# A change to a kernel

A Trainium2 kernel in raw Bass. Each change is traced through the code before it is run; then its result is given, and at the end why.

## The inputs

From the reference program:

~~~python
D_MODEL = 1024
BATCH = 1
SEQ = 128
DEPTH = 2
DEC_BATCH = 1
DEC_SEQ = 512
PAST_LEN = 128
GRID_W = 64
HEAD_DIM = 64
A_HEADS = 6
A_KV = 2
A_GRP = A_HEADS // A_KV
C_HEADS = 6
C_KV = 2
C_GRP = C_HEADS // C_KV
B_GROUPS = 4
B_GROUP_CH = 64
B_WIDTH = B_GROUPS * B_GROUP_CH
A_Q = A_HEADS * HEAD_DIM
A_KVW = A_KV * HEAD_DIM
C_Q = C_HEADS * HEAD_DIM
C_KVW = C_KV * HEAD_DIM
N_BRANCH = 3
WINDOW = 128
BLOCK = 128
CHUNK = 128
N_EXPERTS = 16
EXPERT_FF = 1024
CAP_FACTOR = 2
ROPE_THETA = 10000.0
ROPE_FREQS = HEAD_DIM // 4
EPS = 1e-6
SPLIT_SIZES = (A_Q, A_KVW, A_KVW, B_WIDTH, B_WIDTH, C_Q, C_KVW, C_KVW, N_BRANCH * D_MODEL)
SPLIT_IDX = tuple(int(i) for i in np.cumsum(SPLIT_SIZES)[:-1])
IN_WIDTH = sum(SPLIT_SIZES)
kernel_name = 'hybrid_diffusion_prefix_step'
_drawn_inputs = setup_inputs
def setup_inputs(seed: int = 0) -> dict:
    key = jax.random.key(seed)
    ks = iter(jax.random.split(key, 40))
    def nrm(shape, scale=1.0):
        return jax.random.normal(next(ks), shape, jnp.float32) * scale
    def gain(shape):
        return 1.0 + nrm(shape, 0.02)
    D, E, F = D_MODEL, N_EXPERTS, EXPERT_FF
    return {
        'x_prompt': nrm((BATCH, SEQ, D)),
        'x_sample': nrm((DEC_BATCH, DEC_SEQ, D)),
        'cache_a_k': nrm((DEC_BATCH, DEPTH, PAST_LEN, A_KV, HEAD_DIM)),
        'cache_a_v': nrm((DEC_BATCH, DEPTH, PAST_LEN, A_KV, HEAD_DIM)),
        'cache_c_k': nrm((DEC_BATCH, DEPTH, PAST_LEN, C_KV, HEAD_DIM)),
        'cache_c_v': nrm((DEC_BATCH, DEPTH, PAST_LEN, C_KV, HEAD_DIM)),
        'c': nrm((DEC_BATCH, D)),
        'c_ctx': nrm((D,)),
        'norm1_g': gain((DEPTH, D)),
        'w_mod': nrm((DEPTH, D, 6 * D), 0.5 * D ** -0.5),
        'b_mod': nrm((DEPTH, 6 * D), 0.01),
        'w_in': nrm((DEPTH, D, IN_WIDTH), D ** -0.5),
        'a_q_norm': gain((DEPTH, HEAD_DIM)),
        'a_k_norm': gain((DEPTH, HEAD_DIM)),
        'a_sink': nrm((DEPTH, A_HEADS), 0.5),
        'b_v_norm': gain((DEPTH, B_WIDTH)),
        'b_ws': nrm((DEPTH, B_GROUPS, CHUNK, CHUNK), CHUNK ** -0.5),
        'b_bs': gain((DEPTH, B_GROUPS, CHUNK)),
        'c_q_norm': gain((DEPTH, HEAD_DIM)),
        'c_k_norm': gain((DEPTH, HEAD_DIM)),
        'w_a_o': nrm((DEPTH, A_Q, D), A_Q ** -0.5),
        'w_b_o': nrm((DEPTH, B_WIDTH, D), B_WIDTH ** -0.5),
        'w_c_o': nrm((DEPTH, C_Q, D), C_Q ** -0.5),
        'w_out': nrm((DEPTH, D, D), D ** -0.5),
        'norm2_g': gain((DEPTH, D)),
        'w_router': nrm((DEPTH, D, E), D ** -0.5),
        'b_router': nrm((DEPTH, E), 0.01),
        'w_gate': nrm((DEPTH, E, D, F), D ** -0.5),
        'w_up': nrm((DEPTH, E, D, F), D ** -0.5),
        'w_down': nrm((DEPTH, E, F, D), F ** -0.5),
    }
def setup_inputs(seed=0):
    import zlib
    import numpy as np
    out = dict(_drawn_inputs(seed))
    spreads = {}
    factors = {'cache_a_k': 5.161,
     'cache_a_v': 4.39,
     'cache_c_k': 7.808,
     'cache_c_v': 7.114,
     'norm1_g': 2.931,
     'b_mod': 3.751,
     'a_q_norm': 8.0,
     'a_k_norm': 2.729,
     'a_sink': 8.0,
     'b_v_norm': 8.0,
     'b_bs': 8.0,
     'c_q_norm': 8.0,
     'c_k_norm': 2.906,
     'norm2_g': 6.106,
     'b_router': 8.0}
    for name, (base, spread) in spreads.items():
        noise = np.random.default_rng([zlib.crc32(name.encode()), seed]).standard_normal(out[name].shape)
        drawn = base * np.exp(spread * noise) if base else spread * noise
        out[name] = jnp.asarray(drawn.astype(out[name].dtype))
    for name, factor in factors.items():
        out[name] = (out[name] * factor).astype(out[name].dtype)
    return out
~~~

## The kernel

This version passes the check below. Parts that the changes do not touch are left out, as marked.

~~~python
from contextlib import ExitStack
import concourse.bass as bass
from concourse import mybir
D = 1024
KB = D // 128
NS = 4
NT = NS + 1
N = 128 * NT
DEPTH = 2
HD = 64
E = 16
CS, CP = 64, 16
CT = CS + CP
UB = 4
UNITS_E = 12 * E
AHEAD = 3
ERING = 5
FFC = 6
EPS = 1e-6
SCALE = HD ** -0.5
PARTS = [("gate", 0), ("up", 0)] + [p for e in range(E - 1) for p in (("gate", e + 1), ("down", e), ("up", e + 1))] + \
    [("down", E - 1)]
PART_NO = {p: i for i, p in enumerate(PARTS)}
TURNS_E = [("x", 0)] + [t for p in PARTS for t in ({"gate": [("x", 1)] if p[1] == 0 else [("h", p[1] - 1)],
                                                   "down": [("x", p[1] + 2)] if p[1] + 2 < E else [],
                                                   "up": []}[p[0]])] + [("h", E - 1)]
TURN_E = {t: i for i, t in enumerate(TURNS_E)}
TE = len(TURNS_E)
TURN_AT = {PART_NO[("gate", 0)]: ("x", 1)}
TURN_AT |= {PART_NO[("gate", e + 1)]: ("h", e) for e in range(E - 1)}
TURN_AT |= {PART_NO[("down", e)]: ("x", e + 2) for e in range(E - 2)}
QU, GV, WO = 7, 12, 4
WU = QU + GV + WO
NK = (2, 3, 3)
MC, MR = 8, 16
MODS = MC + MR
UNITS = 16
def unit(u):
    p, kv = divmod(u, 2)
    bi, item = divmod(p, 4)
    return 1 - bi, kv, item, 3 if item == 3 else 4, [4] if item == 3 else [0, 1, 2, 3, 5]
def span(u, b):
    br, kv, item, nt, blocks = unit(u)
    if item == 3 or br == 1 or b == 5:
        return 0, nt
    return max(b - 1, 0), min(b + 2, NS)
def score_steps(u):
    br, kv, item, nt, blocks = unit(u)
    return 1 if item == 3 else (5 if br else 4)
def weave(main, fill):
    out, k = [], 0
    for i, m in enumerate(main):
        out.append(m)
        while k < len(fill) and (k + 1) * len(main) <= (i + 1) * len(fill):
            out += fill[k]
            k += 1
    return out + [t for f in fill[k:] for t in f]
def attention(units):
    def first(u):
        return [("qt", u)] + [("s", u, i) for i in range(score_steps(u))]
    def second(u):
        blocks = unit(u)[4]
        out = []
        for i in range(len(blocks) + 1):
            if i < len(blocks):
                out.append(("st", u, blocks[i]))
            if i:
                out.append(("pv", u, blocks[i - 1]))
        return out
    out, late = first(units[0]) + [("mt", units[0])], []
    for i, u in enumerate(units):
        more = i + 1 < len(units)
        nxt = first(units[i + 1]) if more else []
        own = second(u)
        k = max(len(own) - 3, 1)
        out += weave(own[:k], [[t] for t in late + nxt]) + own[k:-1]
        if more:
            out.append(("mt", units[i + 1]))
        out += [own[-1], ("nm", u)]
        late = [("nt", u // 2)] if u % 2 else []
    return out + late
def steps(l):
    mods = [(l, j) for j in range(MC, MODS)] + ([(l + 1, j) for j in range(MC)] if l + 1 < DEPTH else [])
    pending = []
    def mod():
        if pending:
            return [("ms", *pending.pop())]
        if mods:
            pending.append(mods.pop(0))
            return [("mp", *pending[0])]
        return []
    def part(wu, *parts):
        return [("w", wu, i) for i in parts] if wu < WU else []
    s = []
    if l:
        s += part(0, 0, 1, 2, 3) + part(1, 0, 1, 2, 3)
    s += [("x", 0), ("x", 1), ("x", 2)]
    if l == 0:
        s += [("cond",), ("sq", 0), ("sq", 1)]
        for j in range(MC):
            s.append(("mp", l, j))
            if j:
                s.append(("ms", l, j - 1))
        s += [("ms", l, MC - 1)] + part(0, 0, 1, 2, 3)
    else:
        for i in range(8):
            s += mod()
        s += [("sq", 0), ("sq", 1)]
    s.append(("ht", 0))
    for t in range(NT):
        if t + 3 < NT:
            s.append(("x", t + 3))
        if t + 2 < NT:
            s.append(("sq", t + 2))
        if t + 1 < NT:
            s.append(("ht", t + 1))
        s.append(("q", 0, t))
        if l == 0 and t:
            s += part(1, t - 1)
    s.append(("tab",))
    for t in range(NT):
        s.append(("q", 1, t))
        s.append(("ns", 1, t))
        if t in (1, 3):
            s += mod()
        if t:
            s += part(2, t - 1)
    s += [("nr", 1), ("ws",)]
    for u in (2, 3):
        for t in range(NT):
            s.append(("q", u, t))
            if t < 4:
                s += mod()
            if t:
                s += part(u + 1, t - 1)
            if u == 2:
                s.append(("na", 1, t))
            if u == 3 and t in (1, 3):
                s.append(("kt", 1, t // 2))
# ... lines 140 to 219 left out
STEPS = [steps(l) for l in range(DEPTH)]
ALL = [(l, *s) for l in range(DEPTH) for s in STEPS[l]]
def number(kinds):
    return {k: i for i, k in enumerate(k for k in ALL if k[1] in kinds)}
FG = number(("mp", "ms", "q", "g", "p", "o"))
def emptied_by_act(k):
    return k[1] in ("mp", "g") or k[1] == "q" and k[3] % 2 == 0
FA = {k: i for i, k in enumerate(k for k in FG if emptied_by_act(k))}
FD = {k: i for i, k in enumerate(k for k in FG if not emptied_by_act(k))}
FG_AT = list(FG)
TN = number(("ws", "kt", "qt", "mt", "nt", "sv", "ob"))
TN_AT = list(TN)
TA = {k: i for i, k in enumerate(k for k in TN if k[1] != "sv")}
TD = {k: i for i, k in enumerate(k for k in TN if k[1] in ("kt", "qt", "nt", "sv", "ob"))}
SN = number(("s",))
STN = number(("st",))
PVN = number(("pv",))
MO = number(("mp",))
MS_ROW = {k: i for i, k in enumerate(k for k in ALL if k[1] == "ms" and k[3] >= MC)}
GN = number(("g",))
PN = number(("p",))
MDN = number(("md",))
NSN = number(("ns",))
ON = number(("o",))
WN = number(("w",))
RN = number(("sq", "nr", "bn", "x1"))
def w_last(l, wu):
    if wu < QU:
        return FG[l, "q", wu, NT - 1]
    if wu < QU + GV:
        return FG[l, "g", wu - QU, 1, 1]
    return FG[l, "o", wu - QU - GV, NT - 1]
def w_slot(l, wu):
    return 2 if wu == WU - 1 else (l * (WU - 1) + wu) % 2
def w_before(l, wu):
    if wu == WU - 1:
        return FG[l, "p", GV - 1, 1, 1]
    if wu >= 2:
        return w_last(l, wu - 2)
    return w_last(l - 1, WU - 3 + wu) if l else None
def q_cols(u):
    return [("c", 0), ("c", 256), ("b", 256), ("b", 0), ("v", 0), ("a", 0), ("a", 256)][u]
EARLY = 5
def early(k):
    return k[0] == 0 and k[1] == "mp" and k[2] == 0 and k[3] < MC
MSLOT = [k for k in MO if not early(k)]
MSN = {k: i for i, k in enumerate(MSLOT)}
E_SLOT_N = [len(range(s, E * FFC, ERING)) for s in range(ERING)]
def w_part(k):
    return k[1] == "w" and k[3] == 0
def released(k):
    l, kind = k[:2]
    first = FG[0, "mp", 0, MC - 1 - EARLY] if l == 0 else -1
    if kind == "w":
        b = w_before(l, k[2])
        return first if b is None or l and k[2] < 2 else b
    if kind == "mp":
        if early(k):
            return FG[0, "mp", 0, k[3] - EARLY] if k[3] >= EARLY else -1
        return FG[MSLOT[MSN[k] - 1]] if MSN[k] else first
    if kind == "wo":
        return FG[l, "p", k[2] - 2, 1, 1] if k[2] >= 2 else first
    return FG[l, "q", 0, NT - 1]
LOADS = [sorted([k for k in ALL if k[0] == l and (k[1] in ("mp", "wo") or w_part(k))] + [(l, "vgain")], key=released)
         for l in range(DEPTH)]
def build(nc, A, outs, scratch):
    f32 = mybir.dt.float32
    f32r = mybir.dt.float32r
    u32 = mybir.dt.uint32
    ALU = mybir.AluOpType
    ACT = mybir.ActivationFunctionType
    AX = mybir.AxisListType
    y_prompt, y_sample, new_a_k, new_a_v, new_c_k, new_c_v = outs
    xs_d, xn_d, g_d, graw_d = scratch
    ctx = ExitStack()
    with ctx:
        def sem(name):
            return ctx.enter_context(nc.semaphore(name))
        end = [(nc.sbuf_base + 31) // 32 * 32]
        def place(name, at, shape, dt=f32):
            t = nc.alloc_sbuf_tensor_at(name, shape, dt, offset=int(at))
            return t
        def small(name, shape, dt=f32):
            n = 4
            for d in shape[1:]:
                n *= d
            at = end[0]
            end[0] += (n + 31) // 32 * 32
            return place(name, at, shape, dt)
        ident = small("ident", [128, 128])
        identr = small("identr", [128, 128], f32r)
        maskr = small("maskr", [128, 2, 128], f32r)
        ckraw = small("ckraw", [128, 2, 128])
        condP = small("condP", [128, KB, 32])
        sel = small("sel", [128, 2])
# ... lines 315 to 341 left out
        K = 1024
# ... lines 343 to 361 left out
        WR = [place(f"WR{i}", w_at[i], [128, KB, 256]) for i in range(3)]
        WL = [place(f"WL{i}", w_at[i], [128, KB, 256], f32r) for i in range(3)]
        WH = [place(f"WH{i}", (z_hi, z_hi + 8 * K, z_yc + 8 * K)[i], [128, KB, 256], f32r) for i in range(3)]
        MW = place("MW", z_ring + 16 * K, [128, KB, 256])
        MWE = place("MWE", z_ht, [128, EARLY, KB, 256])
        WOR = place("WOR", z_wo, [128, 2, 3, 256])
        WOL = place("WOL", z_wo, [128, 2, 3, 256], f32r)
        WOH = place("WOH", z_wo + 6 * K, [128, 2, 3, 256], f32r)
        HTH = place("HTH", z_ht, [128, KB, N], f32r)
        HTL = place("HTL", z_ht + 20 * K, [128, KB, N], f32r)
        MG = place("MG", z_mg, [128, KB, N])
        YB = place("YB", z_mg, [128, NT, 512])
        TB = place("TB", z_mg + 10 * K, [128, 2, 4, NT, HD])
        SQA = place("SQA", z_mg, [128, 2, 512])
        TMA = place("TMA", z_gs + 2560, [128, 512])
        YC = place("YC", z_yc, [128, NT, 512])
        YA = place("YA", z_ya, [128, NT, 512])
        OBH = place("OBH", z_ob, [128, 2, N], f32r)
        OBL = place("OBL", z_ob + 5 * K, [128, 2, N], f32r)
        OCH = place("OCH", z_oc, [128, 3, N], f32r)
        OCL = place("OCL", z_oc + 7680, [128, 3, N], f32r)
        OAH = place("OAH", z_yc, [128, 3, N], f32r)
        OAL = place("OAL", z_yc + 7680, [128, 3, N], f32r)
        VS = place("VS", z_vs, [128, 2, NT + 1, 2, HD + 1])
# ... lines 386 to 389 left out
        P = place("P", z_p, [128, 3, 512])
        NP = place("NP", z_np, [128, NS, 128])
        MX = place("MX", z_mt, [128, 2, NS, 66], f32r)
        GS = place("GS", z_gs, [128, 2, 320])
        GT = place("GT", z_gs + 2560, [128, 320])
        XS = [place(f"XS{i}", z_oc + 4 * K * i, [128, D]) for i in range(3)]
        XN = [place(f"XN{i}", z_oc + 12 * K + 4 * K * i, [128, D]) for i in range(2)]
        HM = [place(f"HM{i}", (z_oc + 20 * K, z_qs)[i], [128, D]) for i in range(2)]
        SQC = place("SQC", z_p, [128, 2, 512])
        TMC = place("TMC", z_p + 4 * K, [128, 512])
        JUNK = place("JUNK", z_p, [128, D])
        ROPE = place("ROPE", z_ks, [128, 2, NT, HD])
        GAIN = place("GAIN", z_ks + 2560, [128, 4, HD])
        WSR = place("WSR", z_ks + 4 * K, [128, 4, 128])
        WST = place("WST", z_oc + 8 * K, [128, 4, 128])
        VGAIN = place("VGAIN", z_oc + 10 * K, [128, 256])
        SQB = place("SQB", z_oc + 3 * K, [128, NT * 256])
# ... lines 407 to 409 left out
        MTH = place("MTH", z_oc, [128, KB, N], f32r)
        MTL = place("MTL", z_oc + 20 * K, [128, KB, N], f32r)
# ... lines 412 to 415 left out
        XM = [place(f"XM{i}", z_ht + 20 * K + 4 * K * i, [128, D]) for i in range(2)]
        JUNK2 = place("JUNK2", z_ht + 28 * K, [128, D])
        G1 = place("G1", z_ht + 32 * K, [128, 2, D])
        UPD = place("UPD", z_wo, [128, 2, 256])
        M2 = place("M2", z_mg, [128, 2, 2, D])
        z_r = z_yc + 12 * K
        aff = place("aff", z_r, [128, NT, E])
        slots = place("slots", z_r + 512, [E, 2, CT])
        topv = place("topv", z_r + 1536, [48, CS])
        rmax = place("rmax", z_r + 1792, [128, NT])
        rsum = place("rsum", z_r + 1856, [128, NT])
        rrec = place("rrec", z_r + 1920, [128, NT])
        affT = place("affT", z_r + 2 * K, [48, 512])
        affT2 = place("affT2", z_r + 4 * K, [48, 512])
        e_at = [z_mg + 16 * K, z_ring, z_ring + 16 * K, z_ring + 32 * K, z_mg]
        ER = [place(f"ER{i}", e_at[i], [128, 4, D]) for i in range(ERING)]
        z_m = z_ring + 48 * K
        w_hi = place("w_hi", z_oc, [128, UB, 2, D], f32r)
        w_lo = place("w_lo", z_oc + 32 * K, [128, UB, 2, D], f32r)
        xT = place("xT", z_m, [128, 2, 2, KB, CT], f32r)
        hT = place("hT", z_m + 10 * K, [128, 2, KB, CT], f32r)
        xg = place("xg", z_m + 15 * K, [CT, 2, D])
        hh = place("hh", z_m + 23 * K, [CT, D])
        sil = place("sil", z_m + 27 * K, [CT, D])
        osc = place("osc", z_m + 31 * K, [CT, 2, D])
        g2bc = place("g2bc", z_m + 39 * K, [CT, D])
        assert z_m + 43 * K <= z_mg and z_oc + 64 * K <= z_end + 2048
        ps = ctx.enter_context(nc.psum_tensor("ps", [128, 8, 512], f32))
        w_in = [sem(f"w_in{i}") for i in range(3)]
        m_in = sem("m_in")
        early_in = [sem(f"early_in{i}") for i in range(EARLY)]
        wo_in = [sem(f"wo_in{i}") for i in range(2)]
        e_in = [sem(f"e_in{i}") for i in range(ERING)]
        x_in = [sem(f"x_in{i}") for i in range(3)]
        cond_in = sem("cond_in")
        col_in = sem("col_in")
        par_in = sem("par_in")
        PARS = 11
        const_ready = sem("const_ready")
        cond_silu = sem("cond_silu")
        cond_done = sem("cond_done")
        cond_ready = sem("cond_ready")
        fg_done = sem("fg_done")
        f_act = sem("f_act")
        f_dve = sem("f_dve")
        t_done = sem("t_done")
        t_act = sem("t_act")
        t_dve = sem("t_dve")
        row_saved = sem("row_saved")
        mod_ready = sem("mod_ready")
        sq_done = sem("sq_done")
        xn_ready = sem("xn_ready")
        hq_done = sem("hq_done")
        hq_free = [sem(f"hq_free{i}") for i in range(2)]
        ht_hi = sem("ht_hi")
        ht_lo = sem("ht_lo")
        w_high = sem("w_high")
        w_low = sem("w_low")
        wo_high = sem("wo_high")
        wo_low = sem("wo_low")
        nsq_done = sem("nsq_done")
        nred = sem("nred")
        rs_ready = sem("rs_ready")
        st4_ready = sem("st4_ready")
        y_ready = sem("y_ready")
        ws_ready = sem("ws_ready")
        gelu_done = sem("gelu_done")
        v_ready = sem("v_ready")
        s_done = sem("s_done")
        s_red = sem("s_red")
        mx_ready = sem("mx_ready")
# ... lines 487 to 528 left out
        ADDED = [0, 16 * E, 16 * E + 32 * E]
        def rows_in(l, t):
            if l:
                return xs_d[128 * t:128 * t + 128]
            return A["x_sample"][0, 128 * t:128 * t + 128] if t < NS else A["x_prompt"][0]
        def rows_out(l, t):
            if l < DEPTH - 1:
                return xs_d[128 * t:128 * t + 128]
            return y_sample[0, 128 * t:128 * t + 128] if t < NS else y_prompt[0]
        def w_filled(eng, l, wu):
            n = l + 1 if wu == WU - 1 else (l * (WU - 1) + wu) // 2 + 1
            eng.wait_ge(w_in[w_slot(l, wu)], 16 * n)
        def w_free(eng, l, wu):
            b = w_before(l, wu)
            if b is not None:
                eng.wait_ge(fg_done, b + 1)
        def raw_of(n):
            m = n // 2
            return m % ERING, m // ERING, ER[m % ERING][:, 2 * (n % 2):2 * (n % 2) + 2]
        def pair(v):
            return ("B", "C", "A")[v // 4]
        def turned_out(tok, low):
            if tok[0] == "ob":
                o, i = (OBH, OBL)[low], tok[1]
                if i < 2:
                    return o[:, i, 0:512], ps[:, 5]
                return o[:, 0:2, 512:640], ps[:, 5, 0:256].rearrange("p (g n) -> p g n", g=2)
            bi, item = divmod(tok[1], 4)
            o = ((OCH, OCL), (OAH, OAL))[bi][low]
            if item < 3:
                return o[:, item, 0:512], ps[:, 5]
            return o[:, 0:3, 512:640], ps[:, 5, 0:384].rearrange("p (g n) -> p g n", g=3)
        block = ctx.enter_context(nc.Block())
        @block.sync
        def _(sp):
            sp.dma_start(condrow[0:KB], A["c"][0].rearrange("(k p) -> k p", p=128)).then_inc(cond_in, 16)
            sp.dma_start(condrow[KB:2 * KB], A["c_ctx"].rearrange("(k p) -> k p", p=128)).then_inc(cond_in, 16)
            for l in range(DEPTH):
                def load(k):
                    if k[1] == "mp":
                        _, _, lm, j = k
                        src = A["w_mod"][lm, j].rearrange("p (k n) -> p k n", k=KB)
                        if early(k):
                            if j >= EARLY:
                                sp.wait_ge(fg_done, FG[0, "mp", 0, j - EARLY] + 1)
                            sp.dma_start(MWE[:, j % EARLY], src).then_inc(early_in[j % EARLY], 16)
                        else:
                            n = MSN[k]
                            if n:
                                sp.wait_ge(fg_done, FG[MSLOT[n - 1]] + 1)
                            sp.dma_start(MW[:, :, :], src).then_inc(m_in, 16)
                    elif k[1] == "w":
                        wu = k[2]
                        w_free(sp, l, wu)
                        if l and wu < 2:
                            sp.wait_ge(lo_ready, l * UNITS_E)
                        sp.dma_start(WR[w_slot(l, wu)][:, :, :],
                                     A["w_in_out"][l, wu].rearrange("p (k n) -> p k n", k=KB)
                                     ).then_inc(w_in[w_slot(l, wu)], 16)
                    elif k[1] == "vgain":
                        sp.wait_ge(hq_done, l * 4 * NT + 2 * NT)
                        par(VGAIN[:, :], A["b_v_norm"][l:l + 1].to_broadcast([128, 256]))
                    else:
                        v = k[2]
                        nk = NK[v // 4]
                        if v >= 2:
                            sp.wait_ge(fg_done, FG[l, "p", v - 2, 1, 1] + 1)
                        elif l:
                            sp.wait_ge(added, ADDED[l])
                        sp.dma_start(WOR[:, v % 2, 0:nk], A[f"w_o_{pair(v).lower()}"][l, v % 4].rearrange(
                            "p (k n) -> p k n", k=nk)).then_inc(wo_in[v % 2], 16)
                def par(dst, src):
                    sp.dma_start(dst, src).then_inc(par_in, 16)
                ahead = 2 if l else 0
                for k in LOADS[l][:ahead]:
                    load(k)
                if l:
                    sp.wait_ge(added, ADDED[l])
                if l == 0:
                    for k in LOADS[l][:EARLY]:
                        load(k)
                    ahead = EARLY
                    for d in range(DEPTH):
                        sp.dma_start(bcol[:, d], A["b_col"][d]).then_inc(col_in, 16)
                        sp.dma_start(ncol[:, d], A["n_col"][d]).then_inc(col_in, 16)
                par(ROPE[:, :, :, :], A["rope"])
                par(GAIN.rearrange("p a d -> p (a d)"), A["qk_gain"][l:l + 1].to_broadcast([128, 4 * HD]))
                par(WSR[:, :, :], A["b_ws"][l].rearrange("g p q -> p g q"))
                par(sink[:, :], A["a_sink"][l:l + 1].to_broadcast([128, 6]))
                par(brt[:, :], A["b_router"][l:l + 1].to_broadcast([128, E]))
                par(bs[:, :], A["b_bs"][l])
                par(ckraw[:, :, :], A["cache_k"][l])
                par(wr[:, :, :], A["w_router"][l].rearrange("(k p) n -> p k n", p=128))
                for br in range(2):
                    par(VS[:, br, NT, :, 0:HD], A["cache_v"][l, :, br].rearrange("p (v d) -> p v d", v=2))
                for k in LOADS[l][ahead:]:
                    load(k)
                for m in range(E * FFC):
                    if m == 0:
                        sp.wait_ge(fg_done, w_last(l, WU - 1) + 1)
                        sp.wait_ge(md_lo, (l + 1) * KB)
                    if m == 3:
                        sp.wait_ge(x_ready, (l + 1) * WO * NT)
                    if m == 4:
                        sp.wait_ge(xm_ready, (l + 1) * NT)
                    if m >= ERING:
                        sp.wait_ge(lo_ready, l * UNITS_E + 2 * (m - ERING) + 2)
                    p, e = PARTS[m // 2]
                    w = A[f"w_{p}"]
                    sp.dma_start(ER[m % ERING][:, :, :], w[l, e, m % 2].rearrange("p (k n) -> p k n", k=4)
                                 ).then_inc(e_in[m % ERING], 16)
        @block.gpsimd
        def _(pool):
# ... lines 642 to 650 left out
            for l in range(DEPTH):
                for tok in STEPS[l]:
                    kind = tok[0]
                    key = (l, *tok)
                    if kind == "ms" and tok[2] >= MC:
                        pool.wait_ge(f_dve, FD[key] + 1)
                        c = 256 * (tok[2] - MC)
                        pool.dma_start(graw_d[:, c:c + 256], rowb[:, :]).then_inc(row_saved, 16)
                    elif kind == "kv":
# ... lines 660 to 686 left out
                    elif kind == "g1":
                        pool.wait_ge(g_saved, 32 * (l + 1))
                        pool.wait_ge(fg_done, FG[l, "g", GV - 1, 1, 1] + 1)
                        for s in range(2):
                            pool.dma_start(G1[:, s], g_d[s, 0:1].to_broadcast([128, D])).then_inc(g1_in, 16)
                        pool.wait_ge(md_lo, KB * (l + 1))
                        for a in range(2):
                            for s in range(2):
                                pool.dma_start(M2[:, a, s], g_d[s, 1 + a:2 + a].to_broadcast([128, D])
                                               ).then_inc(m2_in, 16)
                    elif kind == "h2":
# ... lines 698 to 705 left out
                pool.sem_inc(moe_init, 1)
                pool.dma_start(g2bc[0:CS], g_d[0, 3:4, :].to_broadcast([CS, D])).then_inc(g2_in, 16)
                pool.dma_start(g2bc[CS:CT], g_d[1, 3:4, :].to_broadcast([CP, D])).then_inc(g2_in, 16)
                for n in range(AHEAD):
                    pool.wait_ge(hi_ready, l * UNITS_E + n + 1)
# ... lines 711 to 713 left out
                def gather(e):
                    if e >= 2:
                        pool.wait_ge(te_done, l * 2 * TE + 2 * TURN_E["x", e - 2] + 2)
                    pool.indirect_dma_start(xg[:, e % 2], None, xn_d,
                                            bass.IndirectOffsetOnAxis(ap=idxs[:, e:e + 1], axis=0)
                                            ).then_inc(xg_ready[e % 2], 16)
                def add(e):
                    pool.wait_ge(out_ready, l * E + e + 1)
                    pool.wait_ge(added, ADDED[l] + 16 * (1 + l // (DEPTH - 1)) * e)
                    o = osc[:, e % 2]
                    if l < DEPTH - 1:
                        pool.indirect_dma_start(xs_d, bass.IndirectOffsetOnAxis(ap=idxs[:, e:e + 1], axis=0), o, None,
                                                compute_op=ALU.add).then_inc(added, 16)
                    else:
                        pool.indirect_dma_start(y_sample[0], bass.IndirectOffsetOnAxis(ap=idxs[0:CS, e:e + 1], axis=0),
                                                o[0:CS], None, compute_op=ALU.add).then_inc(added, 16)
                        pool.indirect_dma_start(y_prompt[0], bass.IndirectOffsetOnAxis(ap=idxp[:, e:e + 1], axis=0),
                                                o[CS:CT], None, compute_op=ALU.add).then_inc(added, 16)
# ... lines 732 to 740 left out
        def _(pe):
# ... lines 742 to 745 left out
            def bank_of(key):
                n = FG[key]
                if n >= 2:
                    b = FG_AT[n - 2]
                    if b in FA:
                        pe.wait_ge(f_act, FA[b] + 1)
                    else:
                        pe.wait_ge(f_dve, FD[b] + 1)
                return 6 + n % 2
            def t_bank(key):
                n = TN[key]
                if n:
                    b = TN_AT[n - 1]
                    if b in TD:
                        pe.wait_ge(t_dve, TD[b] + 1)
                    else:
                        pe.wait_ge(t_act, TA[b] + 1)
            def turned(srcs):
                for i, s in enumerate(srcs):
                    last = nc.tensor.transpose(ps[:, 5, 128 * i:128 * i + 128], s, ident[:, :])
                last.then_inc(t_done, 1)
            def h_turn(n, src):
                for h in range(2):
                    pe.wait_ge(hq_free[h], n)
                    for k in range(4):
                        last = nc.tensor.transpose(ps[:, 2 + h, 128 * k:128 * k + 128],
                                                   src[:, 512 * h + 128 * k:512 * h + 128 * k + 128], ident[:, :])
                    last.then_inc(hq_done, 1)
            for l in range(DEPTH):
                for tok in STEPS[l]:
                    kind = tok[0]
                    key = (l, *tok)
                    if kind == "mp":
                        _, lm, j = tok
                        if early(key):
# ... lines 781 to 791 left out
                    elif kind == "ms":
                        _, lm, j = tok
                        pe.wait_ge(f_act, FA[l, "mp", lm, j] + 1)
                        bank = bank_of(key)
                        src = part[:, MO[l, "mp", lm, j] % 2]
                        if j < MC:
                            for c in range(2):
                                last = nc.tensor.matmul(ps[:, bank, 2 * c:2 * c + 2], src[:, 128 * c:128 * c + 128],
# ... lines 800 to 833 left out
                    elif kind == "p":
                        _, v, s, h = tok
                        if s == 0 and h == 0:
                            pe.wait_ge(wo_low, l * GV + v + 1)
                        br = pair(v)
                        if v % 4 == 0 and s == 0 and h == 0:
                            of = {"B": ("ob", 2), "C": ("nt", 3), "A": ("nt", 7)}[br]
                            pe.wait_ge(t_dve, TD[l, *of] + 1)
                        oh, ol = {"B": (OBH, OBL), "C": (OCH, OCL), "A": (OAH, OAL)}[br]
                        bank = bank_of(key)
                        nk = NK[v // 4]
                        for k in range(nk):
                            for i, (a, b) in enumerate(((WOH, oh), (WOL, oh), (WOH, ol))):
                                last = nc.tensor.matmul(ps[:, bank, 0:320], a[:, v % 2, k, 128 * s:128 * s + 128],
                                                        b[:, k, 320 * h:320 * h + 320],
                                                        start=k == 0 and i == 0, stop=k == nk - 1 and i == 2)
                        last.then_inc(fg_done, 1)
                    elif kind == "o":
                        _, w0, t = tok
                        if w0 == 0 and t == 0:
                            pe.wait_ge(md_lo, (l + 1) * KB)
                        wu = QU + GV + w0
                        bank = bank_of(key)
                        w = w_slot(l, wu)
                        c = slice(128 * t, 128 * t + 128)
                        for k in range(KB):
                            if t == 0 and k % 2 == 0:
                                pe.wait_ge(w_low, WN[l, "w", wu, k // 2] + 1)
                            for i, (a, b) in enumerate(((MTH, WH), (MTH, WL), (MTL, WH))):
                                last = nc.tensor.matmul(ps[:, bank, 0:256], a[:, k, c], b[w][:, k],
                                                        start=k == 0 and i == 0, stop=k == KB - 1 and i == 2)
                        last.then_inc(fg_done, 1)
                    elif kind == "ws":
                        pe.wait_ge(par_in, 16 * (l * PARS + PARS - 1))
                        t_bank(key)
                        turned([WSR[:, g] for g in range(4)])
                    elif kind == "kt":
                        _, br, i = tok
                        y = (YA, YC)[br]
                        if i == 0:
                            pe.wait_ge(y_ready, (2 * l + (2 - br)) * NT)
                        t_bank(key)
                        rows = [y[:, t, 384:512] for t in range(NT)] + [ckraw[:, br]]
                        turned(rows[0:4] if i == 0 else rows[4:6])
                    elif kind == "qt":
                        br, kv, item, nt, blocks = unit(tok[1])
                        y = (YA, YC)[br]
                        t_bank(key)
                        pairs = [(t, item) for t in range(nt)] if item < 3 else [(NS, g) for g in range(3)]
                        turned([y[:, t, 128 * g:128 * g + 128] for t, g in pairs])
                    elif kind == "sv":
                        t_bank(key)
                        if tok[1] == 0:
                            pe.wait_ge(v_ready, l + 1)
                        for i, t in enumerate(range(2 * tok[1], min(2 * tok[1] + 2, NT))):
                            for g in range(4):
                                last = nc.tensor.matmul(ps[:, 5, 256 * i + 64 * g:256 * i + 64 * g + 64], WST[:, g],
                                                        YB[:, t, 256 + 64 * g:320 + 64 * g], start=True, stop=True)
                        last.then_inc(t_done, 1)
                    elif kind == "ob":
                        t_bank(key)
                        if tok[1] == 0:
                            pe.wait_ge(t_dve, TD[l, "sv", 2] + 1)
                        i = tok[1]
                        turned([YB[:, t, 128 * i:128 * i + 128] for t in range(4)] if i < 2 else
                               [YB[:, NS, 128 * c:128 * c + 128] for c in range(2)])
                    elif kind == "s":
# ... lines 901 to 1066 left out
        def _(act):
            copy = lambda out, src, **kw: nc.scalar.activation(out, src, ACT.Copy, **kw)
            def root(out, src):
                nc.scalar.activation(out, src, ACT.Sqrt, bias=eps[:, :]).then_inc(rs_ready, 1)
# ... lines 1071 to 1074 left out
            for l in range(DEPTH):
                for tok in STEPS[l]:
# ... lines 1077 to 1085 left out
                    elif kind == "sq":
# ... lines 1087 to 1091 left out
                        root(rs5[:, t:t + 1], st5[:, t:t + 1])
                    elif kind == "mp":
                        _, lm, j = tok
                        n = MO[key]
# ... lines 1096 to 1256 left out
                def hi(n):
                    slot, load, raw = raw_of(n)
                    act.wait_ge(e_in[slot], 16 * (l * E_SLOT_N[slot] + load + 1))
                    if n >= UB:
                        act.wait_ge(unit_used, l * UNITS_E + n - UB + 1)
                    copy(w_hi[:, n % UB], raw).then_inc(hi_ready, 1)
                def turned_hi(kind, e):
                    i = TURN_E[kind, e]
                    dst = xT[:, e % 2] if kind == "x" else hT
                    for h in range(2):
                        act.wait_ge(te_done, l * 2 * TE + 2 * i + h + 1)
                        copy(dst[:, 0, 4 * h:4 * h + 4], ps[:, 6 + h, 0:4 * CT].rearrange("p (k n) -> p k n", k=4)
                             ).then_inc(te_hi, 1)
# ... lines 1270 to 1289 left out
        def _(dve):
            steps_ = [0]
            TT, TS, STT = nc.vector.tensor_tensor, nc.vector.tensor_scalar, nc.vector.scalar_tensor_tensor
            def mark(ins):
                steps_[0] += 1
                ins.then_inc(dve_step, 1)
            def done(behind=0):
                dve.wait_ge(dve_step, steps_[0] - behind)
            def link(ins):
                mark(ins)
                done()
# ... lines 1301 to 1310 left out
            for l in range(DEPTH):
                for tok in STEPS[l]:
# ... lines 1313 to 1318 left out
                        if t >= 2:
                            dve.wait_ge(hq_done, l * 4 * NT + 2 * (t - 1))
                        TS(XN[t % 2][:, :], XS[t % 3][:, :], rs5[:, t:t + 1], None, ALU.mult).then_inc(xn_ready, 1)
                    elif kind == "ms":
                        _, lm, j = tok
                        dve.wait_ge(fg_done, FG[key] + 1)
                        bank = 6 + FG[key] % 2
                        if j < MC:
                            dve.wait_ge(col_in, 64)
                            a, k = divmod(2 * j, KB)
                            TT(modcol[:, lm, a, k:k + 2], ps[:, bank, 0:4].rearrange("p (k s) -> p k s", s=2),
                               bcol[:, lm, 2 * j:2 * j + 2, None].to_broadcast([128, 2, 2]), ALU.add
                               ).then_inc(f_dve, 1)
                        else:
                            dve.wait_ge(row_saved, 16 * MS_ROW[key])
                            nc.vector.tensor_copy(rowb[:, :], ps[0:2, bank, 0:256]).then_inc(f_dve, 1)
                        if (lm, j) == (l + 1, MC - 1) or (lm, j) == (0, MC - 1):
                            dve.wait_ge(f_dve, FD[key] + 1)
                            STT(modcol[:, lm, 1], modcol[:, lm, 1], 1.0, ncol[:, lm, :, None].to_broadcast([128, KB, 2]),
                                ALU.add, ALU.mult).then_inc(mod_ready, 1)
                    elif kind == "w":
                        _, wu, i = tok
                        s = w_slot(l, wu)
                        c = slice(2 * i, 2 * i + 2)
                        dve.wait_ge(w_high, WN[key] + 1)
                        TT(WL[s][:, c], WR[s][:, c], WH[s][:, c].bitcast(f32), ALU.subtract).then_inc(w_low, 1)
                    elif kind == "wo":
                        v = tok[1]
                        nk = NK[v // 4]
                        dve.wait_ge(wo_high, l * GV + v + 1)
                        TT(WOL[:, v % 2, 0:nk], WOR[:, v % 2, 0:nk], WOH[:, v % 2, 0:nk].bitcast(f32), ALU.subtract
                           ).then_inc(wo_low, 1)
                    elif kind == "tab":
                        dve.wait_ge(par_in, 16 * (l * PARS + PARS - 1))
                        link(TS(sink8[:, :], sink[:, :], 1.0 / SCALE, None, ALU.mult))
                        for a in range(4):
                            TT(TB[:, 0, a], ROPE[:, 0], GAIN[:, a:a + 1].to_broadcast([128, NT, HD]), ALU.mult)
                            s5 = ROPE[:, 1].rearrange("p t (a b c) -> p t a b c", a=2, b=2)
                            o5 = TB[:, 1, a].rearrange("p t (a b c) -> p t a b c", a=2, b=2)
                            g4 = GAIN[:, a].rearrange("p (a b c) -> p a b c", a=2, b=2)
                            for b in range(2):
                                TT(o5[:, :, :, b], s5[:, :, :, b],
                                   g4[:, None, :, 1 - b].to_broadcast([128, NT, 2, 16]), ALU.mult)
                        TS(MX[:, :, :, :].rearrange("p a t n -> p (a t n)"), ROPE[:, :, :, :].rearrange(
                            "p a t n -> p (a t n)")[:, 0:2 * NS * 66], 0.0, None, ALU.mult)
                        link(nc.vector.memset(VS[:, :, :, :, HD:HD + 1], 1.0))
                    elif kind == "ht":
                        t = tok[1]
                        s = 0 if t < NS else 1
                        if t == 0:
                            dve.wait_ge(mod_ready, l + 1)
                        dve.wait_ge(hq_done, l * 4 * NT + 2 * t + 2)
                        if t >= 2:
                            dve.wait_ge(ht_lo, l * NT + t - 1)
                        for k in range(4):
                            last = TS(HM[t % 2][:, 512 + 128 * k:640 + 128 * k], ps[:, 3, 128 * k:128 * k + 128],
                                      modcol[:, l, 1, 4 + k, s:s + 1], modcol[:, l, 0, 4 + k, s:s + 1],
                                      ALU.mult, ALU.add)
                        last.then_inc(hq_free[1], 1)
                        dve.wait_ge(ht_hi, l * NT + t + 1)
                        c = slice(128 * t, 128 * t + 128)
                        TT(HTL[:, :, c], HM[t % 2][:, :].rearrange("p (k n) -> p k n", k=KB),
                           HTH[:, :, c].bitcast(f32), ALU.subtract).then_inc(ht_lo, 1)
                    elif kind == "q":
                        if key in FD:
                            _, u, t = tok
                            dve.wait_ge(fg_done, FG[key] + 1)
# ... lines 1386 to 1393 left out
                    elif kind == "ns":
                        _, br, t = tok
                        dve.wait_ge(nsq_done, NSN[key] + 1)
                        nc.vector.tensor_reduce(st8[:, 8 * t:8 * t + 8], (SQA, SQC)[br][:, t % 2].rearrange("p (h d) -> p h d", h=8),
                                                axis=AX.X, op=ALU.add).then_inc(nred, 1)
                    elif kind == "nr":
                        dve.wait_ge(rs_ready, RN[key] + 1)
                        link(nc.vector.reciprocal(rs8[:, :], rs8[:, :]))
                    elif kind == "na":
                        _, br, t = tok
                        y = (YA, YC)[br][:, t]
                        tm = (TMA, TMC)[br]
                        if t == 0:
                            dve.wait_ge(f_act, FA[l, "q", (6, 1)[br], 4] + 1)
                        yh = y.rearrange("p (h d) -> p h d", h=8)
                        link(TT(yh, yh, rs8[:, 8 * t:8 * t + 8, None].to_broadcast([128, 8, HD]), ALU.mult))
                        y5 = y.rearrange("p (h a b c) -> p h a b c", h=8, a=2, b=2)
                        t5 = tm[:, :].rearrange("p (h a b c) -> p h a b c", h=8, a=2, b=2)
                        for i, (h0, n) in enumerate(((0, 6), (6, 2))):
                            s4 = TB[:, 1, 2 * br + i, t].rearrange("p (a b c) -> p a b c", a=2, b=2)
                            for b in range(2):
                                mark(TT(t5[:, h0:h0 + n, :, b], y5[:, h0:h0 + n, :, 1 - b],
                                        s4[:, None, :, b].to_broadcast([128, n, 2, 16]), ALU.mult))
                        done()
                        for i, (h0, n) in enumerate(((0, 6), (6, 2))):
                            mark(TT(yh[:, h0:h0 + n], yh[:, h0:h0 + n],
                                    TB[:, 0, 2 * br + i, t:t + 1].to_broadcast([128, n, HD]), ALU.mult))
                        done()
                        TT(y, y, tm[:, :], ALU.add).then_inc(y_ready, 1)
                    elif kind == "bn":
                        dve.wait_ge(gelu_done, 2 * l + 2)
                        nc.vector.tensor_reduce(st4[:, :], SQB[:, :].rearrange("p (h d) -> p h d", h=4 * NT),
                                                axis=AX.X, op=ALU.add).then_inc(st4_ready, 1)
                        dve.wait_ge(par_in, 16 * (l * PARS + PARS))
                        v = YB[:, :, 256:512]
                        link(TT(v, v, VGAIN[:, None, :].to_broadcast([128, NT, 256]), ALU.mult))
                        dve.wait_ge(rs_ready, RN[key] + 1)
                        link(nc.vector.reciprocal(rs4[:, :], rs4[:, :]))
                        for t in range(NT):
                            vt = YB[:, t, 256:512].rearrange("p (g c) -> p g c", g=4)
                            last = TT(vt, vt, rs4[:, 4 * t:4 * t + 4, None].to_broadcast([128, 4, HD]), ALU.mult)
                        last.then_inc(v_ready, 1)
                    elif kind == "sv":
                        dve.wait_ge(t_done, TN[key] + 1)
                        if tok[1] == 0:
                            dve.wait_ge(v_ready, l + 1)
                        for i, t in enumerate(range(2 * tok[1], min(2 * tok[1] + 2, NT))):
                            for g in range(4):
                                u = YB[:, t, 64 * g:64 * g + 64]
                                last = STT(u, ps[:, 5, 256 * i + 64 * g:256 * i + 64 * g + 64], bs[:, g:g + 1], u,
                                           ALU.add, ALU.mult)
                        last.then_inc(t_dve, 1)
                    elif kind == "kt":
                        _, br, i = tok
                        dve.wait_ge(t_act, TA[key] + 1)
                        c = slice(0, 512) if i == 0 else slice(512, 768)
                        n = c.stop - c.start
                        if br == 1 and i == 0:
                            link(nc.vector.memset(ones[64:65, :], 1.0))
                            for v in range(2):
                                for j in range(3):
                                    nc.vector.tensor_copy(KS2[64:65, v, 256 * j:256 * j + 256], ones[64:65, :])
                        nc.vector.tensor_copy(KS2[0:64, :, c], KS1[0:64, :, c].bitcast(f32))
                        TT(KS1[64:128, 0, c], ps[0:64, 5, 0:n], KS1[0:64, 0, c].bitcast(f32), ALU.subtract)
                        TT(KS1[64:128, 1, c], ps[64:128, 5, 0:n], KS1[64:128, 1, c].bitcast(f32),
                           ALU.subtract).then_inc(t_dve, 1)
                    elif kind == "qt":
# ... lines 1461 to 1498 left out
                    elif kind == "nm":
# ... lines 1500 to 1512 left out
                        TT(NP[:, 0:nt, HD * kv:HD * kv + HD], o[:, :, 0:HD],
                           rden[:, 0:nt, None].to_broadcast([128, nt, HD]), ALU.mult).then_inc(n_ready, 1)
                    elif kind in ("nt", "ob"):
                        dve.wait_ge(t_act, TA[key] + 1)
# ... lines 1517 to 1572 left out
                dve.wait_ge(rt_done, l + 1)
                bc = lambda a: a[:, :, None].to_broadcast([128, NT, E])
                link(TT(aff[:, :, :], ps[:, 4, 0:NT * E].rearrange("p (t e) -> p t e", t=NT),
                        brt[:, None, :].to_broadcast([128, NT, E]), ALU.add))
                link(nc.vector.tensor_reduce(rmax[:, :], aff[:, :, :], axis=AX.X, op=ALU.max))
                TT(aff[:, :, :], aff[:, :, :], bc(rmax), ALU.subtract).then_inc(lg_ready, 1)
# ... lines 1579 to 1606 left out
                def lo(n):
                    dve.wait_ge(hi_ready, l * UNITS_E + n + 1)
                    TT(w_lo[:, n % UB], raw_of(n)[2], w_hi[:, n % UB].bitcast(f32), ALU.subtract).then_inc(lo_ready, 1)
                def turned_lo(kind, e):
                    i = TURN_E[kind, e]
                    dst = xT[:, e % 2] if kind == "x" else hT
                    for h in range(2):
                        dve.wait_ge(te_hi, l * 2 * TE + 2 * i + h + 1)
                        TT(dst[:, 1, 4 * h:4 * h + 4], ps[:, 6 + h, 0:4 * CT].rearrange("p (k n) -> p k n", k=4),
                           dst[:, 0, 4 * h:4 * h + 4].bitcast(f32), ALU.subtract).then_inc(te_free, 1)
# ... lines 1617 to 1648 left out
def kernel(**inputs):
# ... lines 1650 to 1653 left out
    def units(w, rows=KB):
        n = w.shape[2] // 256
        return w.reshape(DEPTH, rows, 128, n, 256).transpose(0, 3, 2, 1, 4).reshape(DEPTH, n, 128, rows * 256)
# ... lines 1657 to 1691 left out
    for k, v in a.items():
        arrays[f"in_{k}"] = np.ascontiguousarray(v)
        aps[k] = nc.dram_tensor(f"in_{k}", v.shape, f32, kind="ExternalInput").ap()
    shapes = [(1, 128, D), (1, 512, D)] + [(1, DEPTH, 128, 2, HD)] * 4
    outs = [nc.dram_tensor(f"out_{i}", s, f32, kind="ExternalOutput").ap() for i, s in enumerate(shapes)]
    scratch = [nc.dram_tensor(n, s, f32, kind="Internal").ap()
# ... lines 1698 to 1702 left out
~~~

## The check

Each version is built for the chip and then run in the instruction-level simulator with its race detector on. The run must end, and the outputs must be finite and agree with the reference within bounds. A version can fail by a data race, a semaphore race, a deadlock, NaN or inf, wrong values, a read of memory that it has not written, or a refusal by the build. The simulator fills memory that was never written with NaN and refuses most reads of bytes that still belong to an earlier tile.

## Change 1, to the kernel above

~~~diff
--- before.py
+++ after.py
@@ -103,7 +103,7 @@
                 s.append(("ms", l, j - 1))
         s += [("ms", l, MC - 1)] + part(0, 0, 1, 2, 3)
     else:
-        for i in range(8):
+        for i in range(3):
             s += mod()
         s += [("sq", 0), ("sq", 1)]
     s.append(("ht", 0))
@@ -278,7 +278,7 @@
             return FG[0, "mp", 0, k[3] - EARLY] if k[3] >= EARLY else -1
         return FG[MSLOT[MSN[k] - 1]] if MSN[k] else first
     if kind == "wo":
-        return FG[l, "p", k[2] - 2, 1, 1] if k[2] >= 2 else first
+        return FG[l, "p", k[2] - 2, 1, 1] if k[2] >= 2 else FG[l, "mp", l, MC + 1] if l else first
     return FG[l, "q", 0, NT - 1]
 LOADS = [sorted([k for k in ALL if k[0] == l and (k[1] in ("mp", "wo") or w_part(k))] + [(l, "vgain")], key=released)
          for l in range(DEPTH)]
@@ -450,7 +450,8 @@
         cond_in = sem("cond_in")
         col_in = sem("col_in")
         par_in = sem("par_in")
-        PARS = 11
+        vg_in = sem("vg_in")
+        PARS = 10
         const_ready = sem("const_ready")
         cond_silu = sem("cond_silu")
         cond_done = sem("cond_done")
@@ -587,7 +588,7 @@
                                      ).then_inc(w_in[w_slot(l, wu)], 16)
                     elif k[1] == "vgain":
                         sp.wait_ge(hq_done, l * 4 * NT + 2 * NT)
-                        par(VGAIN[:, :], A["b_v_norm"][l:l + 1].to_broadcast([128, 256]))
+                        sp.dma_start(VGAIN[:, :], A["b_v_norm"][l:l + 1].to_broadcast([128, 256])).then_inc(vg_in, 16)
                     else:
                         v = k[2]
                         nk = NK[v // 4]
@@ -599,7 +600,7 @@
                             "p (k n) -> p k n", k=nk)).then_inc(wo_in[v % 2], 16)
                 def par(dst, src):
                     sp.dma_start(dst, src).then_inc(par_in, 16)
-                ahead = 2 if l else 0
+                ahead = 4 if l else 0
                 for k in LOADS[l][:ahead]:
                     load(k)
                 if l:
@@ -864,7 +865,7 @@
                                                         start=k == 0 and i == 0, stop=k == KB - 1 and i == 2)
                         last.then_inc(fg_done, 1)
                     elif kind == "ws":
-                        pe.wait_ge(par_in, 16 * (l * PARS + PARS - 1))
+                        pe.wait_ge(par_in, 16 * (l * PARS + PARS))
                         t_bank(key)
                         turned([WSR[:, g] for g in range(4)])
                     elif kind == "kt":
@@ -1349,7 +1350,7 @@
                         TT(WOL[:, v % 2, 0:nk], WOR[:, v % 2, 0:nk], WOH[:, v % 2, 0:nk].bitcast(f32), ALU.subtract
                            ).then_inc(wo_low, 1)
                     elif kind == "tab":
-                        dve.wait_ge(par_in, 16 * (l * PARS + PARS - 1))
+                        dve.wait_ge(par_in, 16 * (l * PARS + PARS))
                         link(TS(sink8[:, :], sink[:, :], 1.0 / SCALE, None, ALU.mult))
                         for a in range(4):
                             TT(TB[:, 0, a], ROPE[:, 0], GAIN[:, a:a + 1].to_broadcast([128, NT, HD]), ALU.mult)
@@ -1424,7 +1425,7 @@
                         dve.wait_ge(gelu_done, 2 * l + 2)
                         nc.vector.tensor_reduce(st4[:, :], SQB[:, :].rearrange("p (h d) -> p h d", h=4 * NT),
                                                 axis=AX.X, op=ALU.add).then_inc(st4_ready, 1)
-                        dve.wait_ge(par_in, 16 * (l * PARS + PARS))
+                        dve.wait_ge(vg_in, 16 * (l + 1))
                         v = YB[:, :, 256:512]
                         link(TT(v, v, VGAIN[:, None, :].to_broadcast([128, NT, 256]), ALU.mult))
                         dve.wait_ge(rs_ready, RN[key] + 1)
~~~

### Trace

1. The hunks, in order.
- `steps`: `range(8)` becomes `range(3)`. For l=1 fewer `mod()` tokens come before `("sq", 0)`. Touches STEPS, FG numbering, MW, `m_in`.
- `released`: "wo" 0 and 1 of layer 1 sort at `FG[l, "mp", l, MC + 1]`. Touches the order of `LOADS[1]`.
- New semaphore `vg_in`; `PARS` 11 becomes 10.
- The "vgain" load increments `vg_in` instead of `par_in`. Touches VGAIN.
- `ahead` 2 becomes 4 for l=1: four loads are issued before `sp.wait_ge(added, ADDED[l])`.
- PE "ws" and DVE "tab" wait on `par_in` at `16 * (l * PARS + PARS)`.
- DVE "bn" waits on `vg_in` at `16 * (l + 1)`.

2. `par_in` count. Per layer `par` is called for ROPE, GAIN, WSR, sink, brt, bs, ckraw, wr (8) and VS twice, which makes 10 and equals the new `PARS`. Waits: l=0 at 160, l=1 at 320. The old values were 160 and 336, with vgain as the eleventh. Can a layer 1 increment help reach 160? Layer 1's `par` calls follow `sp.wait_ge(added, ADDED[1])`, met only by layer 0's scatter-adds, which come after "ws" and "tab". Each value is the full total of its batch.

3. `vg_in`. One DMA per layer, waited for at 16 and then 32. Layer 1's vgain load is not in the first four loads (step 5), so it also follows the `added` wait, and "bn" reads VGAIN only after that DMA is complete. What goes with the removed `par_in` wait in "bn"? DVE's later read of `bs` in "sv" stays covered, because DVE has already passed `par_in` at 10 loads in "tab".

4. The step list of layer 1. `mods` holds (1,8) to (1,23): 16 entries, 32 `mod()` calls. The three calls at the head give mp 8, ms 8, mp 9. `FG[1, "mp", 1, 9]` therefore exists. Since "w" tokens are not numbered in FG, with F0 the first FG number of layer 1: mp 8 = F0, ms 8 = F0+1, mp 9 = F0+2, q(0,0..4) = F0+3..F0+7. The token ms 9 arrives at the `mod()` after `("q", 1, 1)`.
Does the longer gap overwrite `part[:, MO % 2]`? The next mp comes only after ms 9, as `pending` is emptied first.
Whether lines 140 to 219 supply the five lost `mod()` calls is left out and is not guessed.

5. `LOADS[1]`, sorted by `released` with `first = -1`:
- w0, w1: -1.
- mp 8: FG of the previous MSLOT entry, layer 0's last mp, (0,"mp",1,7).
- mp 9: F0.
- wo 0, wo 1, mp 10: F0+2.
- w2 and vgain: F0+7.

So `LOADS[1][:4]` is w0, w1, mp 8, mp 9. Without the second hunk the wo loads would rank -1 and take places 3 and 4; now they fall after the `par` block.

6. Can the new order deadlock? mp 9 waits `fg_done >= F0+1`, so PE must run mp 8 of layer 1. That needs the mp 8 DMA, already issued, and PE's expert work of layer 0, whose ER loads were all issued in the l=0 trip. Nothing behind SP's stall is needed. The wo loads sit after mp 9 and their own `added` wait is already met; mp 10 waits for F0+3 (mp 9 done), and "tab" waits only on `par` loads issued earlier. No cycle shows in the printed lines.

7. What does the mp 8 DMA write? `sp.dma_start(MW[:, :, :], src)` with `MW = place("MW", z_ring + 16 * K, [128, KB, 256])`: 8 × 256 × 4 = 8192 bytes, from z_ring+16K to z_ring+24K. `e_at[2] = z_ring + 16 * K` and ER2 is `[128, 4, D]`, 16384 bytes. MW is the first half of ER2, that is `ER[2][:, 0:2]`.
The MoE buffers xT, hT, xg, osc and g2bc start at `z_m = z_ring + 48 * K` and do not meet MW. Only ER2 readers matter.

8. The last use of ER2 in layer 0. m runs 0..95 (E × FFC = 96), slot m % 5 = 2 gives m = 2, 7, …, 92. For m = 92, `raw_of(184)` is `ER[2][:, 0:2]` and `raw_of(185)` is `ER[2][:, 2:4]`. `hi(184)` reads the MW bytes on ACT, then `lo(184)` reads them on DVE after `hi_ready >= 185` and raises `lo_ready` to 185.

9. Before the change, mp 8 came after `sp.wait_ge(added, ADDED[l])`. Now it comes before it. Is the write to MW still ordered after `lo(184)`?
Its own wait is `fg_done >= FG[MSLOT[n - 1]] + 1`, met in layer 0's dense part, before any expert load; that wait alone would not protect ER2. SP's last expert wait, at m = 95, is `lo_ready >= 2*90+2 = 182`, short of 185.
But w0 and w1 precede it in SP's stream, and each runs `if l and wu < 2: sp.wait_ge(lo_ready, l * UNITS_E)`, which is 192. The Trainium skill, DMA: Bandwidth & Descriptors, states that semaphore waits happen on the issuing sequencer before dispatch, so the mp 8 DMA cannot be issued before `lo_ready` reaches 192. That covers `lo(184)`, and through `hi_ready` and `e_in[2]` it covers `hi(184)` and the m = 92 fill. The suspicion closes on that line.

10. PE's earlier read of MW, in (0,"mp",1,7), is closed by the `fg_done` wait in step 9. The mp 9 DMA overwrites MW only after `fg_done >= F0+1`, the completion of mp 8's matmuls. Two loads never share `m_in` in flight, since mp 9 is issued after mp 8's data was consumed: `m_in` steps by whole 16s.

11. With mp 8 loaded early, its matmuls on PE may run before `added` is full. DVE's ms copy into `rowb` keeps `dve.wait_ge(row_saved, 16 * MS_ROW[key])`. Pool's store to `graw_d` sits in Pool's stream after layer 0's `add(e)` calls and after `f_dve`. PSUM banks 6 and 7 are shared with the expert turns (`te_done`, `te_free`); `bank_of` waits only for FG readers. The last turn, ("h", 15), feeds the down matmuls PE issues before mp 8; the wait that joins them lies in the omitted PE lines, as do PE's mp waits (781 to 791).

12. WOR, the target of the later wo loads: `elif l: sp.wait_ge(added, ADDED[l])` is unchanged. Issuing later removes no wait, and the consumers still go through `wo_in`, `wo_high`, `wo_low`.

13. Build. One more semaphore; the printed list plus the omitted lines 487 to 528 stays below the 256 on the core, of which some are reserved. No new operand shapes or SBUF space. `released` reads a key shown to exist in step 4.

14. Weighing. The counts on `par_in` and `vg_in` are exact, the new SP order has no cycle, and no printed line shows a fault. The riskiest new access is the early DMA into MW over ER2, closed by `sp.wait_ge(lo_ready, l * UNITS_E)` in the w0 and w1 loads ahead of it. The remaining uncertainty lies in omitted lines: the five `mod()` calls that must be made up later in `steps`, and the bank 6/7 handover, which would show as a build error or a race. The forecast is a pass.

Verdict before the run: it passes the check (chance of passing: 72 in 100).

### Result

The version passed the check. It also gave the right result on a Trainium2 chip.

## Why change 1 passed

A near version failed with a semaphore race:

~~~text
SemaphoreRace: SP (I-540) increments semaphore 121:par_in from 336 to 352 and is not ordered after DVE (I-22072)'s wait for it >= 336, which can be met by SP (I-521) (incremented it to 192), SP (I-522) (incremented it to 208), SP (I-523) (incremented it to 224), SP (I-524) (incremented it to 240), SP (I-525) (incremented it to 256), SP (I-526) (incremented it to 272), SP (I-527) (incremented it to 288), SP (I-528) (incremented it to 304), SP (I-529) (incremented it to 320), SP (I-530) (incremented it to 336) and also by SP (I-522) (incremented it to 208), SP (I-523) (incremented it to 224), SP (I-524) (incremented it to 240), SP (I-525) (incremented it to 256), SP (I-526) (incremented it to  [cut]
~~~

From that version to this one:

~~~diff
--- before.py
+++ after.py
@@ -451,5 +451,6 @@
         col_in = sem("col_in")
         par_in = sem("par_in")
-        PARS = 11
+        vg_in = sem("vg_in")
+        PARS = 10
         const_ready = sem("const_ready")
         cond_silu = sem("cond_silu")
@@ -588,5 +589,5 @@
                     elif k[1] == "vgain":
                         sp.wait_ge(hq_done, l * 4 * NT + 2 * NT)
-                        par(VGAIN[:, :], A["b_v_norm"][l:l + 1].to_broadcast([128, 256]))
+                        sp.dma_start(VGAIN[:, :], A["b_v_norm"][l:l + 1].to_broadcast([128, 256])).then_inc(vg_in, 16)
                     else:
                         v = k[2]
@@ -865,5 +866,5 @@
                         last.then_inc(fg_done, 1)
                     elif kind == "ws":
-                        pe.wait_ge(par_in, 16 * (l * PARS + PARS - 1))
+                        pe.wait_ge(par_in, 16 * (l * PARS + PARS))
                         t_bank(key)
                         turned([WSR[:, g] for g in range(4)])
@@ -1350,5 +1351,5 @@
                            ).then_inc(wo_low, 1)
                     elif kind == "tab":
-                        dve.wait_ge(par_in, 16 * (l * PARS + PARS - 1))
+                        dve.wait_ge(par_in, 16 * (l * PARS + PARS))
                         link(TS(sink8[:, :], sink[:, :], 1.0 / SCALE, None, ALU.mult))
                         for a in range(4):
@@ -1425,5 +1426,5 @@
                         nc.vector.tensor_reduce(st4[:, :], SQB[:, :].rearrange("p (h d) -> p h d", h=4 * NT),
                                                 axis=AX.X, op=ALU.add).then_inc(st4_ready, 1)
-                        dve.wait_ge(par_in, 16 * (l * PARS + PARS))
+                        dve.wait_ge(vg_in, 16 * (l + 1))
                         v = YB[:, :, 256:512]
                         link(TT(v, v, VGAIN[:, None, :].to_broadcast([128, NT, 256]), ALU.mult))
~~~

The weak place was `par_in` in layer 1. The Trainium skill (DMA: Bandwidth & Descriptors) states that when DMAs in flight share a semaphore, a later one's increments can fill the count before an earlier one has landed. The message agrees.

The near version sent VGAIN through `par`, with `PARS = 11`. DVE's "tab" waited for 16 × (11 + 10) = 336, meant for I-521 to I-530. The VGAIN load, I-540 (336 to 352), waits on `hq_done` and, through w2 ahead of it, on `fg_done` for `("q", 0, 4)`. Neither follows "tab" or the landing of I-521 to I-530, so I-540 could stand in for an unfinished load of ROPE or GAIN. Its effect on a chip: not run.

The original kernel shares the semaphore too. Likely it was protected by mp 8, issued after the `par` block and consumed by PE before `("q", 0, 4)`; by the same page, an engine's completion write lands after its earlier writes. With `ahead = 4` and `range(3)`, mp 8 and mp 9 precede the block, and mp 10 is consumed after "tab".

`.then_inc(vg_in, 16)` with `PARS = 10` closes this: "tab" and "ws" wait for 160 and 320, every increment that can have been issued by then, and "bn" waits for VGAIN on `vg_in` alone.

The trace in hindsight. Step 2 decided it: ten `par` loads, waits of 160 and 320, each a full total. The trace treated `vg_in` as bookkeeping and never asked what ordered VGAIN's increment against the old wait for 336, so it missed that `ahead = 4` together with `range(3)` makes the split necessary. Step 9's closing line, `lo_ready` at 192 against the 185 needed, recounts correctly. Left-out lines carried step 7 ("Only ER2 readers matter", the zone offsets are unprinted), step 5 (layer 0's last mp) and step 13 (the semaphore total). The pass settles the doubts of steps 4 and 11: the five later `mod()` calls and the handover of banks 6 and 7 raised no build error or race.

To carry over. When a change reorders the DMAs of a queue, recheck every wait on a shared DMA semaphore that asks for less than all its increments: name the line that holds the remaining DMA back until the counted ones have landed or the wait has been passed. Where no line does, that DMA can meet the wait early.
